# A change to a kernel

A Trainium2 kernel in Tile for eight cores. Each change is traced through the code before it is run; then its result is given, and at the end why.

## The inputs

From the reference program:

~~~python
D_MODEL = 2048
BATCH = 1
SEQ = 256
DEPTH = 1
PLE_DIM = 256
MIX_WIDTH = D_MODEL
HG_KEY = 128
HG_VAL = 128
HG_WIDTH = MIX_WIDTH // 2
HG_HEADS = HG_WIDTH // HG_KEY
ATT_HEAD_DIM = 128
ATT_WIDTH = MIX_WIDTH - HG_WIDTH
ATT_HEADS = ATT_WIDTH // ATT_HEAD_DIM
DILATED_BRANCHES = ((128, 1), (512, 4), (2048, 16))
ATT_BLOCK = 128
CHUNK = 64
D_FF = 5632
CONV_WIDTH = 3
EPS = 1e-6
IN_SIZES = (HG_WIDTH, HG_WIDTH, HG_WIDTH, HG_WIDTH, ATT_WIDTH, ATT_WIDTH, ATT_WIDTH)
IN_COLS = sum(IN_SIZES)
MEM_LEN = 256
HEAD_DIM = 128
N_CONV_GROUPS = 4
CONV_W = N_CONV_GROUPS * HEAD_DIM
CONV_K = 31
N_FOX_HEADS = 8
FOX_W = N_FOX_HEADS * HEAD_DIM
N_MEM_HEADS = 4
MEM_W = N_MEM_HEADS * HEAD_DIM
MIX_W = CONV_W + FOX_W + MEM_W
Q_BLOCK = 128
FORGET_BIAS_INIT = 2.0
D_IN = 3 * CONV_W + 4 * FOX_W + N_FOX_HEADS + 2 * MEM_W
_drawn_inputs = setup_float32
def setup_float32(seed=0):
    out = dict(first_inputs(seed))
    for name, value in second_inputs(seed + 1).items():
        if name != "x":
            out[name + "_2"] = value
    return out
def setup_float32(seed=0):
    import zlib
    import numpy as np
    out = dict(_drawn_inputs(seed))
    spreads = {}
    factors = {'conv_b': 3.489,
     'mem_2': 3.391,
     'norm_g_2': 4.972,
     'mem_norm_g_2': 8.0,
     'b_f_2': 64.0,
     'conv_b_2': 39.043,
     'conv_ln_g_2': 42.152,
     'conv_ln_b_2': 171.871,
     'w_mem_kv_2': 3.228}
    for name, (base, spread) in spreads.items():
        noise = np.random.default_rng([zlib.crc32(name.encode()), seed]).standard_normal(out[name].shape)
        drawn = base * np.exp(spread * noise) if base else spread * noise
        out[name] = __import__('jax').numpy.asarray(drawn.astype(out[name].dtype))
    for name, factor in factors.items():
        out[name] = (out[name] * factor).astype(out[name].dtype)
    return out
def setup_inputs():
    return {k: jnp.asarray(v).astype(jnp.bfloat16) for k, v in setup_float32(0).items()}
~~~

## The kernel

This version passes the check below. Parts that the changes do not touch are left out, as marked.

~~~python
import contextlib
import numpy as np
import ml_dtypes
import concourse.bass as bass
from concourse import mybir
F = mybir.ActivationFunctionType
ALU = mybir.AluOpType
AX = mybir.AxisListType
ET = mybir.EngineType
BF, F16, F32, U16 = mybir.dt.bfloat16, mybir.dt.float16, mybir.dt.float32, mybir.dt.uint16
EPS = 1e-6
NEG = -1e30
SCALE = 128 ** -0.5
def input_shard_spec():
    c = ("core_a", "core_b", "hbm")
    last2, last3 = (None, c), (None, None, c)
    return {
        "w_in": last3, "w_out": last3, "w_pg": last3, "w_pe": last3, "w_out_2": last3,
        "ln_mix_post": last2, "ln_ffn_post": last2,
        "norm_g_2": last2, "final_g_2": (c,), "mem_norm_g_2": last2,
        "mem_2": last3, "w_down": (None, c, None), "w_mem_kv_2": (None, c, None),
        "conv_w_2": last3, "conv_b_2": last2, "conv_ln_g_2": last2, "conv_ln_b_2": last2,
        "w_conv_pw_2": last3, "hgrn_norm": last2,
    }
# ... lines 25 to 44 left out
def kernel(tc, ins, outs):
    nc = tc.nc
    V, A, P, T, S = nc.vector, nc.scalar, nc.gpsimd, nc.tensor, nc.sync
    GROUP = [list(range(8))]
# ... lines 49 to 51 left out
    HV = [slice(0, 128), slice(128, 256)]
    SYNC = mybir.DependencyInfo(mybir.DependencyClass.Sync, mybir.DependencyReason.DATA)
    with tc.sbuf_pool(name="w", bufs=1) as wp, tc.sbuf_pool(name="wz", bufs=1) as wz, \
# ... lines 55 to 60 left out
        def sb(shape, dt=F16, tag=None, pool=None):
            pool = ap if pool is None else pool
            cnt[0] += 1
            nm = tag or f"t{cnt[0]}"
            return pool.tile(shape, dt, name=nm, tag=nm)
        def reuse(pool, size):
            at = [0]
            def make(shape, dt=F16):
                cnt[0] += 1
                n = int(np.prod(shape[1:])) * (4 if dt == F32 else 2)
                t = pool.tile(shape, dt, name=f"z{cnt[0]}", tag=f"z{cnt[0]}", offset=at[0])
                at[0] += (n + 31) // 32 * 32
                assert at[0] <= size, at
                return t
            return make
# ... lines 76 to 83 left out
        def reuse2(pool, start, size):
            at = [start]
            def make(shape, dt=F16):
                cnt[0] += 1
                n = int(np.prod(shape[1:])) * (4 if dt == F32 else 2)
                t = pool.tile(shape, dt, name=f"z{cnt[0]}", tag=f"z{cnt[0]}", offset=at[0])
                at[0] += (n + 31) // 32 * 32
                assert at[0] <= start + size, at
                return t
            return make
        def bank(dt=F32, n=512):
            return ps.tile([128, n], dt, name="b", tag="b")
        def load(out, in_, after=None):
            d = S.dma_start(out=out, in_=in_)
            if after is not None:
                tc.add_manual_dep(d.ins, after.ins.name, SYNC, reason="bulk load behind an exchange")
            return d
        def rows(src, n, pool=None, after=None):
            t = (pool or sb)([128, n], BF)
            load(t[:], src.rearrange("(o n) -> o n", o=1).to_broadcast([128, n]), after)
            return t
# ... lines 105 to 114 left out
        def pload(out, in_):
            pl.append((out, in_))
# ... lines 117 to 132 left out
        w_in = wz.tile([128, 16, 896], BF, name="w_in", tag="w_in", offset=0)
# ... lines 134 to 149 left out
        w_out = wo.tile([128, 16, 256], BF, name="w_out", tag="w_out", offset=0)
        wov = ins["w_out"][0].rearrange("(k p) c -> p k c", p=128)
        xo = db([128, 2, 256], BF)
        load(xo[:], ins["x"][0, :, ds(pid * 256, 256)].rearrange("(h p) c -> p h c", p=128))
        wpost = rows(ins["ln_mix_post"][0, :], 256, db)
        wfpre = rows(ins["ln_ffn_pre"][0, ds(pid * 256, 256)], 256, db)
        load(w_out[:, :8], wov[:, :8])
        w_pg = sb([128, 16, 256], BF, pool=wp)
        pgv = ins["w_pg"][0].rearrange("(k p) c -> p k c", p=128)
        def load_pg(k, after):
            load(w_pg[:, 4 * k:4 * k + 4], pgv[:, 4 * k:4 * k + 4], after)
# ... lines 161 to 165 left out
        ea_ = [sb([128, 2, 8, 128], tag=f"e1{j}") for j in range(2)]
        eat = [ea_[0][:, h] for h in range(2)]
        erc = [ea_[1][:, h] for h in range(2)]
        st1s = [db([128, 1], F32) for _ in range(2)]
        st1 = [db([128, 8], F32) for _ in range(2)]
# ... lines 171 to 180 left out
        MQ = db([128, 7, 256])
        MK = db([128, 7, 256])
# ... lines 183 to 185 left out
        def send(cc, i, dst, src, rearrange=None):
            kw = dict(rearrange=rearrange) if rearrange else dict(repeat="R p f -> S p R f")
            dst = dst.unsqueeze(2) if len(dst.shape) == 2 else dst
            inc = cc.remote_dma_broadcast_einops(dst, src, remote_sem=cc.sems[i], **kw)
            return cc.wait_inc(cc.sems[i], inc, acquire=[dst])
        def power(m, w=1):
            r = sb([128, w], F32)
            P.tensor_tensor(r[:], m, nhalf[:, :1].to_broadcast([128, w]), ALU.pow)
            return r
        def rstd(sums, n, w=1):
            m = sb([128, w], F32)
            V.tensor_scalar(m[:], sums, 1.0 / n, EPS, ALU.mult, ALU.add)
            return power(m[:], w)
        def rstd8(st, n=2048.0):
            m = sb([128, 1], F32)
            t = sb(list(st.shape), F32, tag=f"rs{len(st.shape)}")
            V.tensor_scalar(t[:], st, 1.0 / n, EPS, ALU.mult, ALU.add, accum_out=m[:])
            return power(m[:])
        def warm(n, o=None):
            o = bank()[:, :128] if o is None else o
            for i in range(n):
                T.matmul(o, wk[:], wk[:], start=True, stop=True)
        def spread(r):
            b = bank()
            T.matmul(b[:, :128], r[:, 0:1].to_broadcast([128, 128]), eye32[:], start=True, stop=True)
            t = sb([128, 128], F32)
            A.activation(t[:], b[:, :128], F.Copy)
            return t
# ... lines 214 to 222 left out
        if True:
# ... lines 224 to 238 left out
            def xtr(hh, j, b):
                for k in range(8):
                    T.transpose(b[:, k * 128:k * 128 + 128], xb[hh][:, (8 * j + k) * 128:(8 * j + k + 1) * 128], eyeb[:])
                xps[hh, j] = b
# ... lines 243 to 247 left out
            def evac(hh, j, a, e):
                V.tensor_tensor(xT[:, 8 * j + a:8 * j + e, HV[hh]], xps[hh, j][:, a * 128:e * 128].rearrange("p (k t) -> p k t", t=128),
                                lnm[:, 8 * j + a:8 * j + e].unsqueeze(2).to_broadcast([128, e - a, 128]), ALU.mult)
            def evac_a(hh, j):
                for k in range(8):
                    m = A.activation(xT[:, 8 * j + k, HV[hh]], xps[hh, j][:, k * 128:k * 128 + 128], F.Copy, scale=lnm[:, 8 * j + k:8 * j + k + 1])
                return m
# ... lines 255 to 258 left out
            def squares(j, last):
                for hh in range(2):
                    c = slice(j * 1024, j * 1024 + 1024)
                    q = A.activation(junk[:, c], xb[hh][:, c], F.Square, accum_out=ss[hh][:, j:j + 1])
                    tc.add_manual_dep(q.ins, last.ins.name, SYNC, reason="after the copies")
                return q
# ... lines 265 to 272 left out
            KS = 12
            def in_mm(u, k):
                T.matmul(acc[u][:, :256], w_in[:, k, u * 128:u * 128 + 128], xT[:, k], start=k == 0, stop=k == 15)
# ... lines 276 to 312 left out
            def seg(s):
                return a2r[:, ds((pid + 8 * s) // 7, 1), :].rearrange("p o t -> p (o t)")
            w_up = wu.tile([128, 16, 1024], BF, name="w_up", tag="w_up", offset=0)
            w_up2 = wu.tile([128, 16, 384], BF, name="w_up2", tag="w_up2", offset=32768)
            uv = ins["w_up"][0].rearrange("(k p) c -> p k c", p=128)
            UC = [(0, 384), (384, 704), (704, 1024), (1024, 1408)]
            def load_up(i, k, after):
                a, e = UC[i]
                o = a if a < 704 else a + 5632 - 704
                dst = w_up[:, 4 * k:4 * k + 4, a:e] if i < 3 else w_up2[:, 4 * k:4 * k + 4]
                return load(dst, uv[:, 4 * k:4 * k + 4, ds(pid * 704 + o, e - a)], after)
            load(w_out[:, 8:], wov[:, 8:], lastu)
            for k in range(4):
                load_up(0, k, lastu)
            for k in range(2):
                load_up(1, k, lastu)
            w_pe = sb([128, 2, 256], BF, pool=wp)
            pb = sb([128, 2, 256], BF)
            mks = fb0([128, 2, 8, 194])
            for m in range(2):
                for n in range(2):
                    b = bank()
                    for a in range(2):
                        T.matmul(b[:], memT[:, a, m * 128:m * 128 + 128], wkv[:, a, n * 512:n * 512 + 512], start=a == 0, stop=a == 1)
                    if n == 0:
                        V.tensor_copy(mks[:, m, :, :128].rearrange("p (h e) c -> p h e c", e=2),
                                      b[:].rearrange("p (h o c) -> p h o c", h=4, o=1).to_broadcast([128, 4, 2, 128]))
                    else:
                        A.activation(mks[:, m, :, 128:192], b[:].rearrange("p (d c) -> p d c", d=8), F.Copy)
                V.tensor_scalar(mks[:, m, :, 192:194], msq[:, m:m + 1].unsqueeze(2).to_broadcast([128, 8, 2]), 1.0 / 2048, 0.0, ALU.mult, ALU.add)
            order.__exit__(None, None, None)
            order = tc.manual_schedule()
            order.__enter__()
            th = zb([128, 2, 256], F32)
            Qb = zb([128, 9, 256])
            Kb = zb([128, 8, 256])
            fx = zb([128, 256])
            A.activation(th[:, 0], seg(1), F.Tanh, scale=0.5)
            A.activation(th[:, 1], seg(0), F.Tanh, scale=0.5)
            tm = zb([128, 2, 3, 128])
            tmb = []
            for hh in range(2):
                b = bank(F16, 1024)
                for j, s in enumerate((2, 3, 6)):
                    T.transpose(b[:, j * 128:j * 128 + 128], seg(s)[:, HV[hh]], eye16)
                tmb.append(b)
            aqs = zb([128, 256])
            V.tensor_scalar(aqs[:], seg(4), SCALE, None, ALU.mult)
            sc = []
            for hh in range(2):
                nk = 128 * (hh + 1)
                b = bank()
                base = 0 if hh == 0 else 256
                T.matmul(b[:, :nk], eyeb[:], kbf[:, base:base + nk], start=True, stop=False)
                T.matmul(b[:, :nk], eyeb[:], kbf[:, base + nk:base + 2 * nk], start=False, stop=False)
                T.matmul(b[:, :nk], aqs[:, HV[hh]], seg(5)[:, :nk], start=False, stop=True)
                sc.append(b)
            V.tensor_scalar(fx[:], th[:, 0], 0.5, 0.5, ALU.mult, ALU.add)
            V.tensor_scalar(Kb[:, 0], th[:, 0], -0.25, 0.25, ALU.mult, ALU.add)
            Tl = [fx]
            def level(l):
                nb = 128 >> l
                Tv = Tl[-1][:].rearrange("p (b e) -> p b e", e=2)
                H = 1 << l
                if l < 6:
                    Tn = zb([128, nb])
                    V.tensor_tensor(Tn[:], Tv[:, :, 0], Tv[:, :, 1], ALU.mult)
                    Tl.append(Tn)
                def side(t, e):
                    return t.rearrange("p (b e h) -> p b e h", e=2, h=H)[:, :, e]
                A.activation(side(MQ[:, l], 1), Tv[:, :, 0:1].to_broadcast([128, nb, H]), F.Copy)
                A.activation(side(MK[:, l], 0), Tv[:, :, 1:2].to_broadcast([128, nb, H]), F.Copy)
            def qstep(l):
                V.tensor_tensor(Qb[:, l + 2], Qb[:, l + 1], MQ[:, l], ALU.mult)
            def kstep(l, eng):
                eng.tensor_tensor(Kb[:, l + 1], Kb[:, l], MK[:, l], ALU.mult)
            level(0)
            V.scalar_tensor_tensor(Qb[:, 0], th[:, 1], 1.0, seg(0), ALU.add, ALU.mult)
            level(1)
            V.tensor_tensor(Qb[:, 1], Qb[:, 0], fx[:], ALU.mult)
            mxs, prs, dens = [], [], []
            def sm_max(hh):
                mx = sb([128, 1], F32)
                V.tensor_reduce(mx[:], sc[hh][:, :128 * (hh + 1)], AX.X, ALU.max, negate=True)
                mxs.append(mx)
            for l in range(2):
                kstep(l, P)
            qstep(0)
            level(2)
            kstep(2, P)
            qstep(1)
            level(3)
            sm_max(0)
            qstep(2)
            level(4)
            sm_max(1)
            qstep(3)
            level(5)
            qstep(4)
            level(6)
            kstep(3, V)
            qstep(5)
            kstep(4, V)
            qstep(6)
            kstep(5, V)
            kstep(6, V)
            V.tensor_scalar(hgn[:], hgn[:], 0.5, None, ALU.mult)
            for hh in range(2):
                A.activation(tm[:, hh], tmb[hh][:, :384].rearrange("p (j c) -> p j c", j=3), F.Copy)
            for hh in range(2):
                nk = 128 * (hh + 1)
                pr = zb([128, nk])
                den = sb([128, 1], F32)
                A.activation(pr[:], sc[hh][:, :nk], F.Exp, bias=mxs[hh][:], accum_out=den[:])
                prs.append(pr)
                dens.append(den)
            gw = zb([128, 2, 128], F32)
            tg = zb([128, 2, 128], F32)
            A.activation(tg[:], tm[:, :, 1], F.Tanh, scale=0.5)
            gh = zb([128, 2, 128], F32)
            def sm_norm(hh):
                V.reciprocal(dens[hh][:], dens[hh][:])
                P.tensor_scalar(prs[hh][:], prs[hh][:], dens[hh][:], None, ALU.mult)
            sms = [zb([128, 7, 128]) for _ in range(2)]
            def rec_scores(hh):
                o = 128 * hh
                b = bank()
                for j in range(4):
                    T.matmul(b[:, j * 128:j * 128 + 128], Kb[:, max(j - 1, 0), HV[hh]], Qb[:, j, HV[hh]], start=True, stop=True)
                b0 = b
                b = bank()
                for j in range(2):
                    T.matmul(b[:, j * 128:j * 128 + 128], Kb[:, 3 + j, HV[hh]], Qb[:, 4 + j, HV[hh]], start=True, stop=True)
                T.matmul(b[:, 256:384], wm[:, :128], eyeb[:], start=True, stop=False)
                for i in range(2):
                    T.matmul(b[64 * i:64 * i + 32, 288 + 64 * i:320 + 64 * i], Kb[:, 5, o + 64 * i:o + 64 * i + 32],
                             Qb[:, 6, o + 64 * i + 32:o + 64 * i + 64], start=False, stop=False)
                T.matmul(b[:64, 320:384], Kb[:, 6, o:o + 64], Qb[:, 7, o + 64:o + 128], start=False, stop=False)
                T.matmul(b[:, 256:384], wm[:, :128], eyeb[:], start=False, stop=True)
                V.tensor_tensor(sms[hh][:, :4], b0[:].rearrange("p (j t) -> p j t", j=4), k16[:, :512].rearrange("p (j t) -> p j t", j=4), ALU.mult)
                A.activation(sms[hh][:, 6], b[:, 256:384], F.Copy)
                V.tensor_tensor(sms[hh][:, 4:6], b[:, :256].rearrange("p (j t) -> p j t", j=2), k16[:, 512:768].rearrange("p (j t) -> p j t", j=2), ALU.mult)
            def rec_out(hh):
                b = bank()
                for j in range(7):
                    T.matmul(b[:, :128], sms[hh][:, j], tm[:, hh, 0], start=j == 0, stop=hh == 0 and j == 6)
                if hh == 1:
                    T.matmul(b[:, :128], sx[:], tm[:, 0, 0], start=False, stop=True)
                ss = sb([128, 1], F32)
                A.activation(junk2[:, :128], b[:, :128], F.Square, accum_out=ss[:])
                return b, rstd(ss[:], 128.0)
            def rec_norm(hh, br):
                b, r = br
                oh = zb([128, 128])
                V.scalar_tensor_tensor(oh[:], b[:, :128], r[:], gw[:, hh], ALU.mult, ALU.mult)
                return oh
            def rec_send(hh, oh):
                warm(5, wb[hh][:, 256:384])
                b = bank(F16, 1024)
                T.transpose(b[:, :128], oh[:], eye16)
                V.tensor_copy(erc_s[hh][:], b[:, :128])
                send(cc, 3 + hh, erc[hh], erc_s[hh][:])
            def att_T(hh):
                nk = 128 * (hh + 1)
                b = bank(F16, 1024)
                for j in range(hh + 1):
                    T.transpose(b[:, j * 128:j * 128 + 128], prs[hh][:, j * 128:j * 128 + 128], eye16)
                pT2 = zb([128, nk])
                A.activation(pT2[:], b[:, :nk], F.Copy)
                return pT2
            def att_out(hh, pT2):
                b = bank()
                if hh == 0:
                    warm(6, b[:, 384:])
                for j in range(hh + 1):
                    T.matmul(b[:, :128], tm[:, j, 2], pT2[:, j * 128:j * 128 + 128], start=j == 0, stop=j == hh)
                A.activation(eat_s[hh][:], b[:, :128], F.Copy)
                send(cc, 1 + hh, eat[hh], eat_s[hh][:])
            for m in range(2):
                send(cc, 11 + m, mkr[:, m], mks[:, m], "R P S F -> S P R F")
            P.tensor_tensor(gh[:], tm[:, :, 1], hgn[:].unsqueeze(1).to_broadcast([128, 2, 128]), ALU.mult)
            rec_scores(0)
            sm_norm(0)
            sm_norm(1)
            rec_scores(1)
            b = bank()
            T.matmul(b[:, :128], Kb[:, 7, :128], Qb[:, 8, 128:], start=True, stop=True)
            sx = zb([128, 128])
            A.activation(sx[:], b[:, :128], F.Copy)
            V.scalar_tensor_tensor(gw[:], tg[:], 1.0, gh[:], ALU.add, ALU.mult)
            ro0 = rec_out(0)
            oh0 = rec_norm(0, ro0)
            pT0 = att_T(0)
            ro1 = rec_out(1)
            pT1 = att_T(1)
            att_out(0, pT0)
            att_out(1, pT1)
            oh1 = rec_norm(1, ro1)
            mw = zb([128, 2, 256], F32)
            wb = [bank() for _ in range(2)]
            def mix(hh, j):
                for c in range(8):
                    marks["m", hh, j] = T.matmul(wb[hh][:, :256], (erc, eat)[j][hh][:, c], w_out[:, 8 * j + c], start=j == 1 and c == 0, stop=j == 0 and c == 7)
            marks = {}
            zb2 = reuse(wz, 28672)
            mwp = zb2([128, 256], F32)
            hr = [zb2([128, 256]) for _ in range(2)]
            def st1_send(hh):
                A.activation(junk2[:, :256], wb[hh][:, :256], F.Square, accum_out=st1s[hh][:])
                send(cc, 5 + hh, st1[hh][:], st1s[hh][:])
                if hh == 0:
                    V.tensor_tensor(mwp[:], wb[0][:, :256], wpp[:], ALU.mult)
                else:
                    V.tensor_tensor(mw[:, hh], wb[hh][:, :256], wpost[:], ALU.mult)
            def st2_send(hh):
                ev = A.activation(junk2[:, :256], hr[hh][:], F.Square, accum_out=st2s[hh][:])
                send(cc, 9 + hh, st2[hh][:], st2s[hh][:])
                return ev
            def tsend(cc, i, hw, dst, src):
                b = bank(F16, 1024)
                for a in range(2):
                    T.transpose(b[:, a * 128:a * 128 + 128], hw[:, a * 128:a * 128 + 128], eye16)
                c = V.tensor_copy(src, b[:, :256])
                send(cc, i, dst, src)
                return c
            rec_send(0, oh0)
            rec_send(1, oh1)
            warm(5, wb[0][:, 256:384])
            mix(0, 1)
            for p_ in pl:
                load(*p_, marks["m", 0, 1])
            mix(1, 1)
            warm(4)
            mix(0, 0)
            st1_send(0)
            mix(1, 0)
            kvb = bank()
            def kv_gather(m):
                for r_ in range(8):
                    T.matmul(kvb[:, 256 * m:256 * m + 194], eye16, mkr[:, m, r_], start=r_ == 0, stop=r_ == 7)
            kv_gather(0)
            warm(4)
            r = rstd8(st1[0][:])
            hw0 = zb2([128, 256])
            V.scalar_tensor_tensor(hw0[:], mwp[:], r[:], xw[:], ALU.mult, ALU.add)
            st1_send(1)
            r1 = rstd8(st1[1][:])
            tsend(cc, 7, hw0, e2[0][:], e2s[0][:])
            kv_gather(1)
            V.scalar_tensor_tensor(hr[1][:], mw[:, 1], r1[:], xo[:, 1], ALU.mult, ALU.add)
            ev = tsend(cc, 8, hr[1], e2[1][:], e2s[1][:])
            warm(7)
            for k in range(2, 4):
                load_up(1, k, ev)
            for k in range(4):
                load_up(2, k, ev)
            V.tensor_tensor(mw[:, 0], wb[0][:, :256], wpost[:], ALU.mult)
            V.scalar_tensor_tensor(hr[0][:], mw[:, 0], r[:], xo[:, 0], ALU.mult, ALU.add)
            st2_send(0)
            ev = st2_send(1)
            for k in range(4):
                load_up(3, k, ev)
            load(pb[:], ins["p"][0, 0].rearrange("(h p) c -> p h c", p=128), ev)
            load(w_pe[:], ins["w_pe"][0].rearrange("(k p) c -> p k c", p=128), ev)
            peT = sb([128, 2, 2, 128])
            mvp = sb([128, 2, 128])
            mkT = sb([128, 256])
            cpar = sb([128, 64], F32)
            def late_mem():
                b = bank(BF, 1024)
                for hh in range(2):
                    for a in range(2):
                        T.transpose(b[:, a * 256 + hh * 128:a * 256 + hh * 128 + 128], pb[:, hh, a * 128:a * 128 + 128], eyeb[:])
                V.tensor_copy(pT[:], b[:, :512].rearrange("p (a m) -> p a m", a=2))
                P.memset(mvp[:], 0.0)
                kv = kvb[:].rearrange("p (m c) -> p m c", m=2)
                mrm = rstd(kv[:, :, 192:193].rearrange("p m o -> p (m o)"), 1.0, 2)
                for m in range(2):
                    V.tensor_scalar(mkn[:, m], kv[:, m, :128], mrm[:, m:m + 1], None, ALU.mult)
                    V.tensor_scalar(mvp[:, m, 64:], kv[:, m, 128:192], mrm[:, m:m + 1], None, ALU.mult)
            def embed():
                b = bank()
                for c in range(2):
                    for a in range(2):
                        T.matmul(b[:, c * 256:c * 256 + 256], w_pe[:, a, c * 128:c * 128 + 128], pT[:, a], start=a == 0, stop=a == 1)
                A.activation(peT[:].rearrange("p h c t -> p c h t"), b[:].rearrange("p (c h t) -> p c h t", c=2, h=2), F.Copy, scale=0.5)
            e2x = ob0([128, 8, 256])
            pT = ob0([128, 2, 256], BF)
            mkn = ob0([128, 2, 128])
            e2v = e2[1][:].rearrange("p r (a t) -> p (r a) t", a=2)
            def weigh2(j, eng):
                eng.tensor_tensor(e2x[:].rearrange("p r (a t) -> p (r a) t", a=2)[:, 4 * j:4 * j + 4], e2v[:, 4 * j:4 * j + 4],
                                  lnm[:, 16 + 4 * j:20 + 4 * j].unsqueeze(2).to_broadcast([128, 4, 128]), ALU.mult)
        w_dn = wd.tile([128, 6, 2048], BF, name="w_dn", tag="w_dn", offset=0)
        w_pw = sb([64, 8, 64], BF, pool=wp)
        w_o2 = sb([128, 8, 2, 256], BF, pool=wp)
        up = fb([128, 11, 258])
        act = [fb([128, 6, 128]) for _ in range(2)]
        cv = fb([128, 11, 128])
        gls = [fb([128, 6, 128]), ob0([128, 6, 128])]
        rss = [sb([128, 8, 256], tag=f"X{h}", pool=ap0) for h in range(2)]
        rs = [sb([128, 8, 256], tag=f"e1{h}") for h in range(2)]
        if True:
            P.memset(up[:, :, :2], 0.0)
            def cp(j, i):
                if i == 5:
                    o = 30 + j if j < 3 else 43
                elif j < 3:
                    o = (5 * j + i) if i < 5 else 15 + 5 * j + i - 6
                else:
                    o = 33 + i if i < 5 else 38 + i - 6
                return cpar[:, o:o + 1]
            R2 = [None, None]
            rr2 = [None, None]
            GRP = ((0, 1, 2, 3), (4, 5, 6, 7), (8, 9, 10))
            def up_mm(hh, gi):
                g = GRP[gi]
                b = bank()
                for j, i in enumerate(g):
                    for k in range(16):
                        lhs = w_up[:, k, i * 128:i * 128 + 128] if i < 8 else w_up2[:, k, i * 128 - 1024:i * 128 - 896]
                        mm = T.matmul(b[:, j * 128:j * 128 + 128], lhs,
                                      (e2[0], e2x)[hh][:, k // 2, (k % 2) * 128:(k % 2) * 128 + 128], start=k == 0, stop=k == 15)
                        if k == 0:
                            marks[hh, i] = mm
                    if i == 2 + (hh == 0):
                        R2[hh] = spread(rr2[hh] if hh else rstd8(st2[0][:]))
                return b
            def up_conv(hh, gi, b):
                g = GRP[gi]
                n = len(g)
                gl = gls[hh]
                V.tensor_tensor(up[:, g[0]:g[0] + n, 2 + hh * 128:130 + hh * 128], b[:, :n * 128].rearrange("p (j t) -> p j t", j=n),
                                R2[hh][:].unsqueeze(1).to_broadcast([128, n, 128]), ALU.mult)
                if hh == 0:
                    if gi == 0:
                        rr2[1] = rstd8(st2[1][:])
                    for j in ((0, 1), (2, 3), ())[gi]:
                        weigh2(j, P)
                for i in g:
                    u = up[:, i, hh * 128:hh * 128 + 130]
                    A.activation(cv[:, i], u[:, 2:], F.Identity, bias=cp(3, i), scale=cp(2, i))
                    V.scalar_tensor_tensor(cv[:, i], u[:, 1:129], cp(1, i), cv[:, i], ALU.mult, ALU.add)
                    V.scalar_tensor_tensor(cv[:, i], u[:, :128], cp(0, i), cv[:, i], ALU.mult, ALU.add)
                if gi == 0:
                    gelu(gl[64:, 0:4], cv[:64, 0:4])
                    gelu(gl[:64, 1:5], cv[64:, 0:4])
                elif gi == 1:
                    gelu(gl[64:, 4:6], cv[:64, 4:6])
                    gelu(gl[:64, 5], cv[64:, 4])
            def gelu(o, i):
                A.activation(o, i, F.Gelu_apprx_tanh)
            def up_act(hh, gi):
                a = act[hh]
                gl = gls[hh]
                if gi == 1:
                    V.tensor_tensor(a[64:, 0], gl[64:, 0], cv[64:, 5], ALU.mult)
                    V.tensor_tensor(a[:, 1:3], gl[:, 1:3], cv[:, 6:8], ALU.mult)
                elif gi == 2:
                    V.tensor_tensor(a[:, 3:6], gl[:, 3:6], cv[:, 8:11], ALU.mult)
            def ffn_up(hh, gi):
                up_conv(hh, gi, up_mm(hh, gi))
                up_act(hh, gi)
            db_ = [[None] * 4 for _ in range(2)]
            def ffn_down(hh, n, ks):
                if ks[0] == 0:
                    db_[hh][n] = bank()
                b = db_[hh][n]
                for k in ks:
                    kk = slice(0 if k else 64, 128)
                    mm = T.matmul(b[:], act[hh][kk, k], w_dn[kk, k, n * 512:n * 512 + 512], start=k == 0, stop=k == 5)
                    marks["d", hh, n, k] = mm
            def down_copy(hh, n):
                d = rss[hh][:, 2 * n:2 * n + 2].rearrange("p d c -> p (d c)")
                if hh == 1 and n == 3:
                    A.activation(d[:, :256], db_[hh][n][:, :256], F.Copy)
                    V.tensor_copy(d[:, 256:], db_[hh][n][:, 256:])
                elif n % 2:
                    V.tensor_copy(d, db_[hh][n][:])
                else:
                    A.activation(d, db_[hh][n][:], F.Copy)
            bu = up_mm(0, 0)
            b_ = bank(BF, 1024)
            T.transpose(b_[:, :64], prm[:], eyeb[:64, :64])
            V.tensor_copy(cpar[:], b_[:, :64])
            up_conv(0, 0, bu)
            up_act(0, 0)
            c1.__exit__(None, None, None)
            ffn_up(0, 1)
            ffn_up(1, 0)
            late_mem()
            ffn_up(0, 2)
            hT0 = sb([128, 256])
            b = bank(F16, 1024)
            for a in range(2):
                T.transpose(b[:, a * 128:a * 128 + 128], hr[0][:, a * 128:a * 128 + 128], eye16)
            A.activation(hT0[:], b[:, :256], F.Copy)
            dv = ins["w_down"][0, 64:, :].rearrange("(k p) c -> p k c", p=128)
            gl_ = [(0, 4), (0, 5), (0, 6), (0, 7), (1, 0), (1, 1)]
            load(w_dn[64:, 0], ins["w_down"][0, :64, :], marks[gl_[0]])
            for k in range(5):
                load(w_dn[:, 1 + k], dv[:, k], marks[gl_[1 + k]])
            load_pg(0, marks[1, 2])
            load_pg(1, marks[1, 2])
            load_pg(2, marks[1, 3])
            load_pg(3, marks[0, 8])
            Dg = sb([128, 16, 64])
            eyeh = sb([128, 64])
            P.tensor_scalar(eyeh[:64], eyep[:64, 128:192], 0.5, None, ALU.mult)
            P.tensor_scalar(eyeh[64:], eyep[64:, 192:256], 0.5, None, ALU.mult)
            for m in range(16):
                P.tensor_scalar(Dg[:, m], eyeh[:], cpar[:, 44 + m:45 + m], None, ALU.mult)
            ffn_up(1, 1)
            embed()
            b = bank(F16, 1024)
            for m in range(2):
                T.transpose(b[:, m * 128:m * 128 + 128], mkn[:, m], eye16)
            V.tensor_copy(mkT[:], b[:, :256])
            w2 = wz.tile([128, 7, 16, 128], BF, name="w2", tag="w2", offset=0)
            i2 = ins["w_in_2"][0].rearrange("(k p) c -> p k c", p=128)
            def w2l(i, c, *m):
                for a in range(2):
                    load(w2[:, i, 8 * a:8 * a + 8], i2[:, 8 * a:8 * a + 8, ds(c, 128)], m[a])
            load(w2[:, 0, :, :64], i2[:, :, ds(pid * 64, 64)], marks[1, 1])
            load(w2[:, 0, :, 64:], i2[:, :, ds(pid * 64 + 512, 64)], marks[1, 2])
            wfl = sb([128, 2, 8], BF)
            load(wfl[:], ins["w_in_2"][0, ds(pid * 256, 256), 4608:4616].rearrange("(k p) c -> p k c", p=128), marks[1, 3])
            bfo = sb([128, 1], BF)
            load(bfo[:], ins["b_f_2"][:, ds(pid, 1)].to_broadcast([128, 1]), marks[1, 3])
            w2l(2, pid * 128 + 2560, marks[1, 4], marks[1, 6])
            cvb = rows(ins["conv_b_2"][0, :], 64, None, marks[1, 7])
            lng = rows(ins["conv_ln_g_2"][0, :], 64, None, marks[1, 7])
            lnb = rows(ins["conv_ln_b_2"][0, :], 64, None, marks[1, 7])
            fing = rows(ins["final_g_2"][:], 256, None, marks[1, 7])
            load(w_pw[:], ins["w_conv_pw_2"][0].rearrange("(k p) c -> p k c", p=64), marks[1, 7])
            e4 = [sb([128, 8, 256], tag="e20"), ub([128, 8, 256])]
            e5 = [ub([128, 8, 256]) for h in range(2)]
            efx = [ub([128, 8, 128]) for h in range(2)]
            ecm = [ub([128, 8, 128]) for h in range(2)]
            e7 = ub([128, 2, 8, 258], U16)
            e7b = ub([128, 8, 132], U16)
            e7bs = sb([128, 132], U16)
            stc = [ub([128, 8, 2], F32) for _ in range(2)]
            ecx = sb([128, 2, 8, 194], tag="mkr")
            ec = [ecx[:64, h, :, :128] for h in range(2)]
            st3 = [ub([128, 8], F32) for _ in range(2)]
            st5 = [ub([128, 8, 9], F32) for _ in range(2)]
            st3s = [sb([128, 1], F32) for _ in range(2)]
            st5s = [sb([128, 9], F32) for _ in range(2)]
            stcs = [sb([128, 2], F32) for _ in range(2)]
            e4s = [sb([128, 256]) for _ in range(2)]
            e5s = [sb([128, 256]) for _ in range(2)]
            ecs = [sb([64, 128]) for _ in range(2)]
            fxs = [sb([128, 128]) for _ in range(2)]
            cms = [sb([128, 128]) for _ in range(2)]
            e7s = [sb([128, 258], U16) for _ in range(2)]
            c2 = tc.collective(replica_groups=GROUP, sems=23, stream="second",
                               shared_outs=[t[:] for t in e4 + e5 + efx + ecm + stc + st3 + st5 + rs] + [e7[:], e7b[:], ecx[:]])
            cc = c2.__enter__()
            for n in range(4):
                ffn_down(0, n, range(6))
                down_copy(0, n)
            send(cc, 20, rs[0][:], rss[0][:], "R P S F -> S P R F")
            ub2 = reuse2(wu, 32768, 12288)
            w2l(1, pid * 128 + 1536, marks["d", 0, 0, 0], marks["d", 0, 1, 0])
            bu = up_mm(1, 2)
            w2l(4, (pid // 2) * 128 + 5640, marks[1, 9], marks[1, 10])
            up_conv(1, 2, bu)
            def reduce_T(hh):
                b = bank()
                for a in range(2):
                    for r in range(8):
                        T.matmul(b[:, a * 128:a * 128 + 128], rs[hh][:, r, a * 128:a * 128 + 128], eye16, start=r == 0, stop=r == 7)
                return b
            sq = [sb([128, 256], BF) for _ in range(2)]
            yw = [sb([128, 256]), e4s[1]]
            h2T = [e4s[0]]
            hT = [hT0, e2s[1]]
            hb = [ub2([128, 256], F32) for _ in range(2)]
            h3T = [sb([128, 2, 128]) for _ in range(2)]
            R4, r4 = [None, None], [None, None]
            col = lambda a: slice(a * 128, a * 128 + 128)
            def weigh(hh, b):
                marks["w", hh] = V.tensor_tensor(yw[hh][:].rearrange("p (a t) -> p a t", a=2), b[:, :256].rearrange("p (a t) -> p a t", a=2),
                                                 cpar[:, 60:62].unsqueeze(2).to_broadcast([128, 2, 128]), ALU.mult)
            def sq_y(hh, b):
                A.activation(sq[hh][:], b[:, :256], F.Square)
            def y_stats(hh):
                b = bank()
                for a in range(2):
                    marks["s", hh] = T.matmul(b[:, :1], sq[hh][:, col(a)], oneb[:], start=a == 0, stop=a == 1)
                A.activation(st3s[hh][:], b[:, :1], F.Copy)
                send(cc, hh, st3[hh][:], st3s[hh][:])
            def spread3(hh):
                R4[hh] = spread(r4[hh])
            def two(t):
                return t.rearrange("p (a t) -> p a t", a=2)
            def scaled(eng, o, i, hh):
                eng.tensor_tensor(two(o), two(i), R4[hh][:].unsqueeze(1).to_broadcast([128, 2, 128]), ALU.mult)
            hp1 = ub2([128, 256], F32)
            def resid0():
                spread3(0)
                t = sb([128, 256], F32, tag="r2t")
                scaled(V, t[:], yw[0][:], 0)
                V.tensor_tensor(h2T[0][:], t[:], hT[0][:], ALU.add)
            def resid0b():
                V.tensor_tensor(hb[0][:], h2T[0][:], peT[:, 0].rearrange("p c t -> p (c t)"), ALU.add)
            def resid1b():
                scaled(P, hb[1][:], yw[1][:], 1)
                P.tensor_tensor(hb[1][:], hb[1][:], hp1[:], ALU.add)
            def gate_mm(src, b=None, cols=(0, 1), mid=None):
                if b is None:
                    b = bank()
                for a in cols:
                    for k in range(16):
                        if a == 1 and k == 8 and mid is not None:
                            mid()
                        marks["g", a] = T.matmul(b[:, col(a)], w_pg[:, k, col(a)], src[:, k // 2, (k % 2) * 128:(k % 2) * 128 + 128], start=k == 0, stop=k == 15)
                return b
            sga = [[ub2([128, 128], F32) for _ in range(2)] for _ in range(2)]
            def gate_out(hh):
                t = sb([128, 256], F32, tag="sgt")
                for a in range(2):
                    V.tensor_tensor(t[:, col(a)], sga[hh][a][:], peT[:, hh, a], ALU.mult)
                h3 = h3T[hh][:].rearrange("p a t -> p (a t)")
                V.tensor_tensor(h3, t[:], hb[hh][:], ALU.add)
                for a in range(2):
                    V.tensor_scalar(e5s[hh][:, col(a)], h3T[hh][:, a], cpar[:, 62 + a:63 + a], None, ALU.mult)
                A.activation(sq[hh][:], h3, F.Square)
                send(cc, 4 + hh, e5[hh][:], e5s[hh][:])
            def logits(hh):
                b = bank()
                for a in range(2):
                    T.matmul(b[:, 1:9], e5s[hh][:, col(a)], wfl[:, a], start=a == 0, stop=a == 1)
                for a in range(2):
                    T.matmul(b[:, 0:1], sq[hh][:, col(a)], oneb[:], start=a == 0, stop=a == 1)
                A.activation(st5s[hh][:], b[:, :9], F.Copy)
            def logits_send(hh):
                send(cc, 6 + hh, st5[hh][:], st5s[hh][:])
            R3, r3 = [None, None], [None, None]
            def scales(hh):
                r3[hh] = rstd8(st5[hh][:, :, 0])
            y0 = reduce_T(0)
            sq_y(0, y0)
            ffn_down(1, 0, range(3))
            ffn_down(1, 1, range(3))
            y_stats(0)
            up_act(1, 2)
            weigh(0, y0)
            load(w2[:, 3, :8], i2[:, :8, ds(pid * 128 + 3584, 128)], marks["s", 0])
            junk1 = sb([128, 1])
            A.activation(junk1[:], eyeh[:, :1], F.Exp)
            r4[0] = rstd8(st3[0][:])
            for n in range(2, 4):
                ffn_down(1, n, range(3))
            ffn_down(1, 0, range(3, 5))
            P.tensor_tensor(hp1[:], e2s[1][:], peT[:, 1].rearrange("p c t -> p (c t)"), ALU.add)
            resid0()
            ffn_down(1, 0, range(5, 6))
            down_copy(1, 0)
            send(cc, 2, e4[0][:], e4s[0][:])
            for n in range(1, 4):
                ffn_down(1, n, range(3, 6))
                down_copy(1, n)
            send(cc, 21, rs[1][:], rss[1][:], "R P S F -> S P R F")
            tri, one = qb([128, 128], BF), qb([128, 128], BF)
            tri_d = nc.inline_tensor(tri_c, name="tri_c")
            load(tri[:], tri_d[:, :128], marks["d", 1, 3, 5])
            load(one[:], tri_d[:, 128:], marks["d", 1, 3, 5])
            load(w2[:, 3, 8:], i2[:, 8:, ds(pid * 128 + 3584, 128)], marks["d", 1, 3, 5])
# ... lines 883 to 925 left out
            def e5k(hh, k):
                return e5[hh][:, k // 2, (k % 2) * 128:(k % 2) * 128 + 128]
            def proj(hh, i):
                b = bank()
                for k in range(16):
                    mm = T.matmul(b[:, :128], w2[:, i, k], e5k(hh, k), start=k == 0, stop=k == 15)
                marks["p", hh, i] = mm
                return b
            def silu2(dst, x2, eng, tag):
                t = sb(list(x2.shape), F32, tag=f"silu{tag}")
                A.activation(t[:], x2, F.Tanh)
                if eng is P:
                    P.tensor_tensor(t[:], t[:], x2, ALU.mult)
                    P.tensor_tensor(dst, t[:], x2, ALU.add)
                    return
                eng.scalar_tensor_tensor(dst, t[:], 1.0, x2, ALU.add, ALU.mult)
            def conv_in(hh, b):
                t0 = qb([128, 128])
                V.tensor_tensor(t0[:], b[:, :128], R3[hh][:], ALU.mult)
                sgb = qb([64, 128], F32)
                A.activation(sgb[:], t0[64:, :], F.Tanh, scale=0.5)
                V.scalar_tensor_tensor(U2[:64, 30 + hh * 128:158 + hh * 128], sgb[:], 1.0, t0[:64, :], ALU.add, ALU.mult)
                V.scalar_tensor_tensor(U2[64:, 29 + hh * 128:157 + hh * 128], sgb[:], 1.0, t0[:64, :], ALU.add, ALU.mult)
            def conv(hh):
                b = bank()
                for m in range(16):
                    kk = 128 if m < 15 else 64
                    T.matmul(b[:, :64], U2[:kk, hh * 128 + 2 * m:hh * 128 + 2 * m + 128], Dg[:kk, m], start=m == 0, stop=m == 15)
                V.scalar_tensor_tensor(cvy[hh][:], b[:, :64], 1.0, cvb[:], ALU.mult, ALU.add, accum_out=stcs[hh][:, 0:1])
                A.activation(junk2[:, :64], cvy[hh][:], F.Square, accum_out=stcs[hh][:, 1:2])
                send(cc, 8 + hh, stc[hh][:], stcs[hh][:])
            nm = [sb([128, 1], F32) for _ in range(2)]
            rc = [None, None]
            def conv_norm_a(hh):
                s2 = sb([128, 2], F32)
                V.tensor_reduce(s2[:], stc[hh][:].rearrange("p r s -> p s r"), AX.X, ALU.add)
                V.tensor_scalar(nm[hh][:], s2[:, 0:1], -1.0 / 512, None, ALU.mult)
                vr = sb([128, 1], F32)
                V.scalar_tensor_tensor(vr[:], s2[:, 0:1], nm[hh][:], s2[:, 1:2], ALU.mult, ALU.add)
                V.tensor_scalar(vr[:], vr[:], 512 * EPS, 512 * EPS, ALU.add, ALU.max)
                rc[hh] = power(vr[:])
            def conv_norm_b(hh):
                P.tensor_scalar(cvy[hh][:], cvy[hh][:], nm[hh][:], rc[hh][:], ALU.add, ALU.mult)
                P.tensor_tensor(cvy[hh][:], cvy[hh][:], lnw[:], ALU.mult)
                P.tensor_tensor(cvy[hh][:], cvy[hh][:], lnb[:], ALU.add)
            def conv_silu(hh):
                cvs = sb([128, 64], tag=f"cvs{hh}")
                silu2(cvs[:], cvy[hh][:], V, "c")
                return cvs
            def conv_send(hh, cvs):
                b = bank(F16, 1024)
                T.transpose(b[:64, :128], cvs[:], eye16)
                A.activation(ecs[hh][:], b[:64, :128], F.Copy)
                send(cc, 10 + hh, ec[hh][:], ecs[hh][:])
            def sm1(b, nk, tag):
                mx = sb([128, 1], F32, tag=f"mx{tag}")
                V.tensor_reduce(mx[:], b[:, :nk], AX.X, ALU.max, negate=True)
                p_ = sb([128, nk], tag=f"p{tag}")
                den = sb([128, 1], F32, tag=f"dn{tag}")
                A.activation(p_[:], b[:, :nk], F.Exp, bias=mx[:], accum_out=den[:])
                return p_, den
            def sm2(pd, eng=None):
                p_, den = pd
                V.reciprocal(den[:], den[:])
                (eng or V).tensor_scalar(p_[:], p_[:], den[:], None, ALU.mult)
            def ptrans(p_, nk, tag):
                b2 = bank(F16, 1024)
                for j in range(nk // 128):
                    T.transpose(b2[:, j * 128:j * 128 + 128], p_[:, j * 128:j * 128 + 128], eye16)
                pt = sb([128, nk], tag=f"pt{tag}")
                A.activation(pt[:], b2[:, :nk], F.Copy)
                return pt
            def ev_q(hh, b):
                V.scalar_tensor_tensor(fqT[hh][:], b[:, :128], SCALE, R3[hh][:], ALU.mult, ALU.mult)
            def ev_k(hh, b):
                V.tensor_tensor(fkT[:, HV[hh]], b[:, :128], R3[hh][:], ALU.mult)
            def fox_v(hh):
                b = bank()
                for k in range(16):
                    T.matmul(b[:, :128], e5k(hh, k), w2[:, 3, k], start=k == 0, stop=k == 15)
                A.activation(fvt[:, hh], b[:, :128], F.Copy, scale=r3[hh][:])
            def mem_q(hh):
                b = proj(hh, 4)
                V.scalar_tensor_tensor(mqT[hh][:], b[:, :128], SCALE, R3[hh][:], ALU.mult, ALU.mult)
            def gates(hh, i, dst):
                b = proj(hh, i)
                gt = qb([128, 128], F32)
                V.scalar_tensor_tensor(gt[:], b[:, :128], 0.5, R3[hh][:], ALU.mult, ALU.mult)
                silu2(dst[hh][:], gt[:], V, hh)
            def mem_scores(hh):
                b = bank()
                T.matmul(b[:, :256], mqT[hh][:], mkT[:], start=True, stop=True)
                return sm1(b, 256, f"m{hh}")
            def forget(hh):
                t = sb([128, 1], F32)
                V.tensor_reduce(t[:], st5[hh][:, :, ds(pid + 1, 1)].rearrange("p r o -> p (r o)"), AX.X, ALU.add)
                V.scalar_tensor_tensor(zz[:, hh:hh + 1], t[:], r3[hh][:], bfo[:], ALU.mult, ALU.add)
            def forget_log():
                A.activation(nlf[:], zz[:], F.Softplus, scale=-1.0)
                A.activation(junk1[:], zz[:, :1], F.Exp, scale=0.0)
            nls = [sb([128, 2], BF) for _ in range(3)]
            def forget_parts():
                r_ = nlf
                for i in range(3):
                    P.tensor_copy(nls[i][:], r_[:])
                    if i < 2:
                        d = sb([128, 2], F32, tag=f"nd{i}")
                        P.tensor_tensor(d[:], r_[:], nls[i][:], ALU.subtract)
                        r_ = d
            def fox_scores(hh):
                b = bank()
                def add(o, h, m, stop):
                    for i in range(3):
                        T.matmul(o, nls[i][:, h:h + 1].to_broadcast([128, 128]), m, start=False, stop=stop and i == 2)
                o = b[:, hh * 128:hh * 128 + 128]
                T.matmul(o, eyeb[:], kbf[:, 768:896], start=True, stop=False)
# ... lines 1042 to 1049 left out
            def fox_out(hh, pt):
                b = bank()
                for j in range(hh + 1):
                    T.matmul(b[:, :128], fvt[:, j], pt[:, j * 128:j * 128 + 128], start=j == 0, stop=j == hh)
                V.tensor_tensor(fxs[hh][:], b[:, :128], fgs[hh][:], ALU.mult)
                send(cc, 12 + hh, efx[hh][:], fxs[hh][:])
            def mem_out(hh, pt):
                b = bank()
                for j in range(2):
                    T.matmul(b[:, :128], mvp[:, j], pt[:, j * 128:j * 128 + 128], start=j == 0, stop=j == 1)
                V.tensor_tensor(cms[hh][64:], b[64:, :128], gts[hh][64:], ALU.mult)
            def conv_out(hh):
                b = bank()
                for c in range(8):
                    T.matmul(b[:64, :128], w_pw[:, c], ec[hh][:, c], start=c == 0, stop=c == 7)
                V.tensor_tensor(cms[hh][:64], b[:64, :128], gts[hh][:64], ALU.mult)
                send(cc, 14 + hh, ecm[hh][:], cms[hh][:])
            ob_ = [None, None]
            def out_mm(hh, j, first):
                if first:
                    ob_[hh] = bank()
                    for a in range(2):
                        T.matmul(ob_[hh][:, :256], h3T[hh][:, a], eyep[:, 128 - a * 128:384 - a * 128], start=a == 0, stop=False)
                for c in range(8):
                    T.matmul(ob_[hh][:, :256], (efx, ecm)[j][hh][:, c], w_o2[:, c, j], start=False, stop=not first and c == 7)
            def out_send(hh):
                V.tensor_tensor(e7s[0][:, :256].bitcast(F16), ob_[0][:, :256], fing[:], ALU.mult)
                A.activation(junk2[:, :256], ob_[0][:, :256], F.Square, accum_out=e7s[0][:, 256:258].bitcast(F32))
                send(cc, 16, e7[:, 0], e7s[0][:])
            def out_cols(a, j):
                b = obc[a]
                if j == 1:
                    for k in range(2):
                        T.matmul(b[:, :128], h3T[1][:, k], eyep[:, 128 + (a - k) * 128:256 + (a - k) * 128], start=k == 0, stop=False)
                for c in range(8):
                    T.matmul(b[:, :128], (efx, ecm)[j][1][:, c], w_o2[:, c, j, col(a)], start=False, stop=j == 0 and c == 7)
            def out_part(a):
                b, d = obc[a], (e7s[1], e7bs)[a]
                A.activation(junk2[:, col(a)], b[:, :128], F.Square, accum_out=e7bs[:, 128 + 2 * a:130 + 2 * a].bitcast(F32))
                V.tensor_tensor(d[:, :128].bitcast(F16), b[:, :128], fing[:, col(a)], ALU.mult)
                send(cc, (17, 22)[a], (e7[:, 1, :, :128], e7b[:])[a], (e7s[1][:, :128], e7bs[:])[a])
            ob = [sb([128, 2048], BF, tag=f"X{h}", pool=ap0) for h in range(2)]
            def final(hh):
                if hh:
                    r = rstd8(e7b[:, :, 128:132].bitcast(F32))
                else:
                    r = rstd8(e7[:, 0, :, 256:258].bitcast(F32).rearrange("p r o -> p (r o)"))
                for j in range(2):
                    o = ob[hh][:, j * 1024:j * 1024 + 1024].rearrange("p (r c) -> p r c", r=4)
                    i = e7[:, hh, 4 * j:4 * j + 4, :256].bitcast(F16)
                    if hh:
# ... lines 1101 to 1104 left out
                        V.tensor_scalar(o[:, :c, 128:], i2_[:, :c], r[:], None, ALU.mult)
                    else:
                        V.tensor_scalar(o[:, :2 + j], i[:, :2 + j], r[:], None, ALU.mult)
                        A.activation(o[:, 2 + j:], i[:, 2 + j:], F.Copy, scale=r[:])
# ... lines 1109 to 1188 left out
~~~

## The check

Each version is built for the chip and then run in the instruction-level simulator with its race detector on. The run must end, and the outputs must be finite and agree with the reference within bounds. A version can fail by a data race, a semaphore race, a deadlock, NaN or inf, wrong values, a read of memory that it has not written, or a refusal by the build. The simulator fills memory that was never written with NaN and refuses most reads of bytes that still belong to an earlier tile. Tile gives a tile its slot at its first write; tiles of one tag take their slots in the order in which the code first writes them, while other ready work may be reordered; a deadlock over slots is found when the kernel is built. The race detector takes semaphore waits and drains, with what follows from them, as order. Queue order serves between TensorE's matmuls and transposes, except in the row-tile case below; on another engine it does not order a compute instruction's write after an earlier compute instruction's read, whatever the distance. It also counts as data races, when nothing orders them, two engines on one PSUM bank and 32-partition quadrant, reads included; two matmuls from different row tiles of one tiling mode into one bank and quadrant; and two Pool instructions in which different Q7 cores both read or both write the same 16 partitions, the cores being counted from each operand's start partition. A wait on an engine's compute instruction covers its earlier compute instructions. Most reads of SBUF or PSUM bytes last written under another tensor's name are refused, padding included.

## Change 1, to the kernel above

~~~diff
--- before.py
+++ after.py
@@ -512,7 +512,7 @@
             wb = [bank() for _ in range(2)]
             def mix(hh, j):
                 for c in range(8):
-                    marks["m", hh, j] = T.matmul(wb[hh][:, :256], (erc, eat)[j][hh][:, c], w_out[:, 8 * j + c], start=j == 1 and c == 0, stop=j == 0 and c == 7)
+                    marks["m", hh, j, c] = marks["m", hh, j] = T.matmul(wb[hh][:, :256], (erc, eat)[j][hh][:, c], w_out[:, 8 * j + c], start=j == 1 and c == 0, stop=j == 0 and c == 7)
             marks = {}
             zb2 = reuse(wz, 28672)
             mwp = zb2([128, 256], F32)
@@ -539,6 +539,7 @@
             rec_send(1, oh1)
             warm(5, wb[0][:, 256:384])
             mix(0, 1)
+            load_up(1, 2, marks["m", 0, 1, 0])
             for p_ in pl:
                 load(*p_, marks["m", 0, 1])
             mix(1, 1)
@@ -562,8 +563,7 @@
             V.scalar_tensor_tensor(hr[1][:], mw[:, 1], r1[:], xo[:, 1], ALU.mult, ALU.add)
             ev = tsend(cc, 8, hr[1], e2[1][:], e2s[1][:])
             warm(7)
-            for k in range(2, 4):
-                load_up(1, k, ev)
+            load_up(1, 3, ev)
             for k in range(4):
                 load_up(2, k, ev)
             V.tensor_tensor(mw[:, 0], wb[0][:, :256], wpost[:], ALU.mult)
@@ -647,8 +647,6 @@
                 if hh == 0:
                     if gi == 0:
                         rr2[1] = rstd8(st2[1][:])
-                    for j in ((0, 1), (2, 3), ())[gi]:
-                        weigh2(j, P)
                 for i in g:
                     u = up[:, i, hh * 128:hh * 128 + 130]
                     A.activation(cv[:, i], u[:, 2:], F.Identity, bias=cp(3, i), scale=cp(2, i))
@@ -691,6 +689,8 @@
                     V.tensor_copy(d, db_[hh][n][:])
                 else:
                     A.activation(d, db_[hh][n][:], F.Copy)
+            for j in range(4):
+                weigh2(j, P if j == 1 else V)
             bu = up_mm(0, 0)
             b_ = bank(BF, 1024)
             T.transpose(b_[:, :64], prm[:], eyeb[:64, :64])
@@ -698,8 +698,8 @@
             up_conv(0, 0, bu)
             up_act(0, 0)
             c1.__exit__(None, None, None)
+            ffn_up(1, 0)
             ffn_up(0, 1)
-            ffn_up(1, 0)
             late_mem()
             ffn_up(0, 2)
             hT0 = sb([128, 256])
~~~

### Trace

1. The hunks, in order.
 - `mix`: each matmul also stores `marks["m", hh, j, c]`. Only the Python dictionary changes.
 - After `mix(0, 1)`: `load_up(1, 2, marks["m", 0, 1, 0])` is added, writing `w_up[:, 8:12, 384:704]` through queue S.
 - After `warm(7)`: the loop `range(2, 4)` shrinks to `load_up(1, 3, ev)`.
 - `up_conv`: the two `weigh2(j, P)` calls per group (gi 0 and 1) go.
 - Before `up_mm(0, 0)`: four `weigh2` calls, j = 0, 2, 3 on V and j = 1 on P, writing `e2x` from `e2[1]` and `lnm`.
 - `ffn_up(1, 0)` moves ahead of `ffn_up(0, 1)`, touching `cv`, `up`, `gls`, `R2`, `marks` and tag "b".

2. Key and coverage. `mix(0, 1)` has hh=0, j=1, and c=0 stores ("m",0,1,0) before the new load looks it up. The only other four-part keys begin with "d". The segments of column group 1 are k=0,1 (earlier, behind `lastu`), k=2 (new) and k=3 (behind `ev`): 0..3, each once. The source is `uv[:, 8:12, ds(pid*704+384, 320)]`, the same slice as before, and 384+320 = 704 fits 1024.

3. Does the earlier load strike bytes still owned by an older tile of `wu`? `w_up` already had its first write at `load_up(0, 0, lastu)`, so the tile holds its slot. The k=2 slice is disjoint from every other load, and its readers are the matmuls of `up_mm` from i=3 (columns 384..511) on, which Tile orders behind the DMA. `w_up2` starts at byte 32768, after 16·1024·2 = 32768 bytes. No overlap.

4. Can the new wait on S block something the matmul needs? The matmul at c=0 needs `eat[0]`, sent in `att_out(0, pT0)`, and `w_out[:, 8]`, loaded by `load(w_out[:, 8:], wov[:, 8:], lastu)`. Both precede it in the code. The next S loads already wait for c=7 of the same run, so waiting for c=0 ahead of them asks for nothing later. No cycle.

5. `weigh2` by hand. j=0 writes flat rows 0..3 of 16 with `lnm[:, 16:20]`; j=1 rows 4..7 with 20:24; j=2 rows 8..11; j=3 rows 12..15 with 28:32. Together they fill all 8×256 values of `e2x`. Inputs and output are SBUF tiles from partition 0, so GpSimd is legal for j=1, and the hang the Trainium skill describes for VectorE inputs starting in different quadrants does not arise. V and P write disjoint rows.

6. Is `e2[1]` there? `tsend(cc, 8, hr[1], e2[1][:], ...)` ends in `wait_inc(..., acquire=[dst])`, earlier in the code and inside `c1`. The new calls come later in the code than that `wait_inc`, so the read follows the acquire.

7. Whose bytes does `e2x` take? The `ob0` allocator is not printed. If it lies over `w_out`, the last reader is `mix(1, 0)`, long before the new place. The tile's first write would then wait for that release, whether V or P comes first. `gls[1]` is now also written earlier, in `up_conv(1, 0)`, still after that matmul, at an offset of its own.

8. V now waits for `e2[1]` before `rstd8(st2[0][:])`. Could a peer be held up in turn? Every core issues sends 7, 8, 9 and 10 before the `weigh2` block, and none of them reads `e2x`. The exchange completes without it.

9. The reordered convolution. `up_mm(1, 0)` at i=2 calls `spread(rr2[1])`, and `rr2[1]` is still set in `up_conv(0, 0)` under `gi == 0`. `up_conv(1, 0)` reads `up[:, i, 128:258]`; columns 128 and 129 for i=0..3 come from `up_conv(0, 0)`, which writes 2..129. The memset columns 0:2 matter to hh=0 only.

10. `cv` is shared by both halves. Does hh=1 overwrite cv 0..3 that hh=0 still needs? Both readers, `gelu(gl[64:, 0:4], ...)` and `gelu(gl[:64, 1:5], ...)`, run in `up_conv(0, 0)`. `up_act(0, 1)` reads `gl` and cv 5..7, and `up_conv(0, 1)` writes cv 4..7 itself. `up_conv(1, 1)` still follows `up_act(0, 1)`. Tile orders write after read.

11. Banks of tag "b": open around the swap are `kvb` (until `late_mem`), one group bank and one spread bank. The swap changes only which half comes first, each group bank being evacuated by its own `up_conv`. No slot is held across its own wait.

12. `marks[0, 4]` to `marks[0, 7]` and `marks[1, 0]` to `marks[1, 3]` are all set before the `w_dn` loads. Those loads wait on (0,4) first and then on the earlier (1,0), a wait already met.

13. Weighing: no fault was found. The riskiest new access is V's early write of `e2x` from `e2[1]`, closed by the `acquire=[dst]` in `send` and by `mix(1, 0)` preceding it. The remaining doubt is the unprinted `ob0`. The forecast is a pass.

Verdict before the run: it passes the check (chance of passing: 88 in 100).

### Result

The version passed the check.

## Why change 1 passed

A near version read memory that it had not written, or went out of bounds:

~~~text
concourse.bass_interp.WorkerFailure: Worker process crashed during simulation: 1 (exit code 1), 2 (exit code 1), 3 (exit code 1), 4 (exit code 1), 5 (exit code 1), 6 (exit code 1), 7 (exit code 1), 8 (exit code 1)
Worker 1 raised RuntimeError: Attempt to read data for sbuf tensor z116_840 (id: 125) accessed memory that's potentially conflicting with
- w_out_161 (line 150, id: 18)
(The other workers' errors are in this exception's `raised`, and on stderr.)
~~~

From that version to this one:

~~~diff
--- before.py
+++ after.py
@@ -648,6 +648,4 @@
                     if gi == 0:
                         rr2[1] = rstd8(st2[1][:])
-                    for j in ((0, 1), (2, 3), ())[gi]:
-                        weigh2(j, P)
                 for i in g:
                     u = up[:, i, hh * 128:hh * 128 + 130]
@@ -692,4 +690,6 @@
                 else:
                     A.activation(d, db_[hh][n][:], F.Copy)
+            for j in range(4):
+                weigh2(j, P if j == 1 else V)
             bu = up_mm(0, 0)
             b_ = bank(BF, 1024)
~~~

The place most easily broken is `e2x` under the new order. `ffn_up(1, 0)` now runs before `ffn_up(0, 1)`, and with hh=1 `up_mm` reads `e2x[:, k // 2, ...]` for k = 0..15, all sixteen 128-column blocks.

Each `weigh2(j, ...)` fills blocks 4j to 4j+3. The line `for j in range(4): weigh2(j, P if j == 1 else V)` ahead of `bu = up_mm(0, 0)` therefore writes blocks 0..15 before any of them is read.

The near version kept `((0, 1), (2, 3), ())[gi]` inside `up_conv` for hh=0. There `up_conv(0, 0)` filled blocks 0..7 only. Blocks 8..15 waited for `up_conv(0, 1)`, which the swap puts after `up_mm(1, 0)`, so from k=8 the matmul read bytes that nothing had written under that name. The message says `z116_840` conflicts with `w_out_161`; The lines that differ move only the writes of `e2x`, so `z116_840` is `e2x`, laid over the dead `w_out`. The check's own rule decides it: most reads of bytes last written under another tensor's name are refused, and this matmul's read was.

Tile orders a read only behind writes that come earlier in the code, so no wait could have repaired the late ones.

On a chip. No chip run of this version is shown, and a pass in the simulator leaves that open.

The trace in hindsight. The forecast was right. Step 5 decided it: its count holds, j = 0..3 giving blocks 0..15 with `lnm` columns 16 to 31. It did not join this to step 9, where `up_mm(1, 0)` needs all sixteen blocks before `up_conv(0, 1)`. The last step accordingly called the write after `mix(1, 0)` the riskiest access, not the completeness of `e2x` at its first read.



Step 7 rested on the unprinted `ob0`. The near version's message supports its supposition that `e2x` lies over `w_out`, and the pass settles that the release is respected in the simulator. The claim that `gls[1]` has "an offset of its own" remains a guess from unprinted lines, though the pass agrees with it.

To carry over. When a change moves a consumer earlier, list every slice it reads and check that each producer call, including those tucked inside another group's helper, still comes before it in the code; in reused memory a missing part is another tensor's bytes.
